# A change to a kernel

A Trainium2 kernel in Tile for eight cores. Each change is traced through the code before it is run; then its result is given, and at the end why.

## The inputs

From the reference program:

~~~python
D_MODEL = 1024
BATCH = 1
SEQ = 256
DEPTH = 2
N_A_LAYERS = DEPTH // 2
N_B_LAYERS = DEPTH - N_A_LAYERS
HEAD_DIM = 64
SB_HEADS = D_MODEL // HEAD_DIM
NSA_HEADS = D_MODEL // HEAD_DIM
NSA_KV_GROUPS = 4
NSA_HPG = NSA_HEADS // NSA_KV_GROUPS
CMP_LEN = 32
CMP_STRIDE = 16
CMP_HIDDEN = 256
SEL_LEN = 64
SEL_TOPK = 16
WINDOW = 512
D_FF = 4 * D_MODEL
ROPE_THETA = 500000.0
ROT_DIM = HEAD_DIM // 4
Q_BLOCK = 128
NORM_EPS = 1e-5
NEG = -1e30
FORCED_SCORE = 1e6
kernel_name = "yoco_stickbreaking_nsa_hybrid"
_drawn_inputs = setup_float32
def setup_float32(seed: int = 0) -> dict:
    key = jax.random.key(0)
    ks = jax.random.split(key, 16)
    f32 = jnp.float32
    def w(k, shape, fan_in):
        return jax.random.normal(k, shape, f32) * fan_in ** -0.5
    x = jax.random.normal(ks[0], (BATCH, SEQ, D_MODEL), f32)
    norm_gain = 1.0 + 0.02 * jax.random.normal(ks[1], (DEPTH, 2, D_MODEL), f32)
    sb_w_qkv = w(ks[2], (N_A_LAYERS, D_MODEL, 3 * SB_HEADS * HEAD_DIM), D_MODEL)
    sb_w_o = w(ks[3], (N_A_LAYERS, SB_HEADS * HEAD_DIM, D_MODEL), SB_HEADS * HEAD_DIM)
    kv_norm = 1.0 + 0.02 * jax.random.normal(ks[4], (D_MODEL,), f32)
    nsa_w_kv = w(ks[5], (D_MODEL, 3 * 2 * NSA_KV_GROUPS * HEAD_DIM), D_MODEL)
    cmp_pos = 0.1 * jax.random.normal(ks[6], (2, CMP_LEN, HEAD_DIM), f32)
    cmp_w1 = w(ks[7], (2, CMP_LEN * HEAD_DIM, CMP_HIDDEN), CMP_LEN * HEAD_DIM)
    cmp_w2 = w(ks[8], (2, CMP_HIDDEN, HEAD_DIM), CMP_HIDDEN)
    nsa_w_q = w(ks[9], (N_B_LAYERS, D_MODEL, NSA_HEADS * HEAD_DIM + 3 * NSA_HEADS), D_MODEL)
    nsa_gate_b = 0.1 * jax.random.normal(ks[10], (N_B_LAYERS, 3 * NSA_HEADS), f32)
    nsa_w_o = w(ks[11], (N_B_LAYERS, NSA_HEADS * HEAD_DIM, D_MODEL), NSA_HEADS * HEAD_DIM)
    mlp_w1 = w(ks[12], (DEPTH, D_MODEL, D_FF), D_MODEL)
    mlp_w2 = w(ks[13], (DEPTH, D_FF, D_MODEL), D_FF)
    final_norm = 1.0 + 0.02 * jax.random.normal(ks[14], (D_MODEL,), f32)
    return {"x": x, "norm_gain": norm_gain, "sb_w_qkv": sb_w_qkv, "sb_w_o": sb_w_o,
            "kv_norm": kv_norm, "nsa_w_kv": nsa_w_kv, "cmp_pos": cmp_pos, "cmp_w1": cmp_w1,
            "cmp_w2": cmp_w2, "nsa_w_q": nsa_w_q, "nsa_gate_b": nsa_gate_b, "nsa_w_o": nsa_w_o,
            "mlp_w1": mlp_w1, "mlp_w2": mlp_w2, "final_norm": final_norm}
def setup_float32(seed=0):
    import zlib
    import numpy as np
    out = dict(_drawn_inputs(seed))
    spreads = {}
    factors = {'kv_norm': 8.0, 'cmp_pos': 3.185, 'nsa_gate_b': 6.347, 'final_norm': 2.868}
    for name, (base, spread) in spreads.items():
        noise = np.random.default_rng([zlib.crc32(name.encode()), seed]).standard_normal(out[name].shape)
        drawn = base * np.exp(spread * noise) if base else spread * noise
        out[name] = __import__('jax').numpy.asarray(drawn.astype(out[name].dtype))
    for name, factor in factors.items():
        out[name] = (out[name] * factor).astype(out[name].dtype)
    return out
def setup_inputs():
    return {k: jnp.asarray(v).astype(jnp.bfloat16) for k, v in setup_float32(0).items()}
~~~

## The kernel

This version passes the check below. Parts that the changes do not touch are left out, as marked.

~~~python
import numpy as np
import ml_dtypes
import concourse.bass as bass
from contextlib import ExitStack
from concourse import mybir
BF = mybir.dt.bfloat16
F32 = mybir.dt.float32
AF = mybir.ActivationFunctionType
ALU = mybir.AluOpType
AX = mybir.AxisListType
GROUPS = [list(range(8))]
EPS = 1e-5
NEG = -1e30
ALL = ("core_a", "core_b", "hbm")
def input_shard_spec():
    return {
        "sb_w_o": (None, None, ALL),
        "nsa_w_o": (None, None, ALL),
        "mlp_w1": (None, None, ALL),
        "mlp_w2": (None, ALL, None),
    }
N_START, N_PX, N_ATT, N_WO, N_UP, N_SUM, N_NSA, N_CMP = 3, 0, 2, 4, 0, 0, 0, 3
def const_tables():
# ... lines 24 to 33 left out
    other = (i + 64) % 128
# ... lines 35 to 37 left out
    m_cmp_q = np.concatenate([m_cmp[:128], m_cmp[128:]], axis=1)
# ... lines 39 to 60 left out
    for p in range(128):
        d = p % 64
        if d < 16:
            cos[p] = np.cos(ang[d % 8])
            sin[p] = np.sin(ang[d % 8]) * (1.0 if d < 8 else -1.0)
    some = np.ones((128, 2))
    some[:, 0] = i >= 31
    same = np.where(i[:, None] % 16 == i[None, :] % 16, 1.0, 0.0)
    return tables, np.concatenate([cos, sin, some], axis=1).astype(np.float32), same.astype(np.float32)
def kernel(tc, ins, outs):
    with ExitStack() as es:
        es.enter_context(tc.manual_schedule())
        build(es, tc, ins, outs[0])
def build(es, tc, ins, out):
    nc = tc.nc
    tables, f32_np, same_np = const_tables()
    W = es.enter_context(tc.sbuf_pool(name="weights", bufs=1))
    S = es.enter_context(tc.sbuf_pool(name="state", bufs=1))
    T = es.enter_context(tc.sbuf_pool(name="temps", bufs=2))
    P = es.enter_context(tc.psum_pool(name="psum", bufs=1))
    def one(name):
        return P.tile([128, 512], F32, tag="one", name=name, bufs=3)
    def two(name):
        return P.tile([128, 2, 512], F32, tag="two", name=name, bufs=2)
    mm = nc.tensor.matmul
    act = nc.scalar.activation
    dve = nc.vector
    pool = nc.gpsimd
    def halves(name, shape, dtype=BF):
        return [S.tile(shape, dtype, name=f"{name}_{t}") for t in range(2)]
    o_all = [halves(f"o_all{l}", [128, 8, 128]) for l in range(2)]
    h_all = [halves(f"h_all{l}", [128, 8, 128]) for l in range(3)]
    s_all = [S.tile([128, 8, 2], F32, name=f"s_all{l}") for l in range(3)]
    y_all = [halves(f"y_all{l}", [128, 8, 128]) for l in range(2)]
    f_all = halves("f_all", [128, 8, 128])
    shared = [t[:] for pair in (*o_all, *h_all, *y_all, s_all, f_all) for t in pair]
    cc = es.enter_context(tc.collective(replica_groups=GROUPS, shared_outs=shared, sems=19))
    sems = iter(cc.sems)
    def gather(dst, src, pat="R p f -> S p R f", **sizes):
        sem = next(sems)
        inc = cc.remote_dma_broadcast_einops(dst, src, remote_sem=sem, repeat=pat, sizes=sizes or None)
        cc.wait_inc(sem, inc, acquire=[dst])
    def a2a(dst, src, pat="R P S F -> S P R F"):
        sem = next(sems)
        inc = cc.remote_dma_broadcast_einops(dst, src, remote_sem=sem, rearrange=pat)
        cc.wait_inc(sem, inc, acquire=[dst])
    gate = [None]
    def dma(dst, src, eng=None):
        i = (eng or nc.sync).dma_start(out=dst, in_=src)
        if gate[0] is not None and eng is None:
            tc.add_manual_dep(
                i.ins, gate[0].ins.name,
                mybir.DependencyInfo(mybir.DependencyClass.Sync, mybir.DependencyReason.DATA),
                reason="keep bulk loads behind the exchange")
            gate[0] = None
        return i
    x_nat = halves("x_nat", [128, 1024])
    xv = ins["x"][0].rearrange("(t p) d -> p t d", p=128)
    C = {}
    cbt = {}
    for name, (a, where) in tables.items():
        cbt[name] = (W.tile(list(a.shape), BF, name="cb_" + name), nc.inline_tensor(a, name="tab_" + name))
        for key, (lo, hi) in where.items():
            C[key] = cbt[name][0][:, lo:hi]
    rows = W.tile([32, 128], BF, name="rows")
    rows2 = W.tile([40, 128], BF, name="rows2")
    rows3 = W.tile([8, 128], BF, name="rows3")
    w_qk = [W.tile([128, 4, 128], BF, name=f"w_qk{i}") for i in range(4)]
    w_v = [W.tile([128, 4, 128], BF, name=f"w_v{h}") for h in range(2)]
    qkv_v = ins["sb_w_qkv"][0].rearrange("(k p) (j c) -> p k j c", p=128, j=3)
    x_sl = S.tile([128, 2, 128], BF, name="x_sl")
    w_o = [W.tile([128, 8, 128], BF, name=f"w_o{l}") for l in range(2)]
    w_1 = [[W.tile([128, 2, 512], BF, name=f"w_1{l}{h}") for h in range(4)] for l in range(2)]
    w_2 = [[W.tile([128, 1024], BF, name=f"w_2{l}{h}") for h in range(4)] for l in range(2)]
    w_kv = [W.tile([128, 8, 128], BF, name=f"w_kv{s}") for s in range(2)]
    w_vv = [W.tile([128, 4, 128], BF, name=f"w_vv{h}") for h in range(2)]
    w_q = [W.tile([128, 4, 128], BF, name=f"w_q{h}") for h in range(2)]
    w_g = W.tile([128, 8, 48], BF, name="w_g")
    w_c1 = [[W.tile([128, 4, 256], BF, name=f"w_c1{c}{i}") for i in range(4)] for c in range(2)]
    w_c2 = W.tile([128, 2, 2, 64], BF, name="w_c2")
    w_c2k = W.tile([128, 2, 2, 64], BF, name="w_c2k")
    gate_b = W.tile([128, 48], BF, name="gate_b")
    cf = W.tile([128, f32_np.shape[1]], F32, name="cf")
    c_f32 = nc.inline_tensor(f32_np, name="tab_f32")
    same = W.tile([128, 128], F32, name="same")
    c_same = nc.inline_tensor(same_np, name="tab_same")
    dma(x_nat[0][:], xv[:, 0, :])
    dma(rows[:], ins["norm_gain"].rearrange("l j (k p) -> (l j k) p", p=128), nc.scalar)
    dma(x_nat[1][:], xv[:, 1, :], nc.scalar)
    pid = nc.sync.partition_id()
    pid_dve = nc.vector.partition_id()
    grp = pid // 2
    nc.scalar.preload_act_table_set("natural_log_exp_and_others")
    def load_wo(l, src):
        dma(w_o[l][:], src.rearrange("(p k) c -> p k c", p=128))
    def load_w1(l, h):
        dma(w_1[l][h][:], ins["mlp_w1"][l].rearrange("(k p) f -> p k f", p=128)[:, 2 * h:2 * h + 2, :])
    def load_w2(l, h):
        dma(w_2[l][h][:], ins["mlp_w2"][l].rearrange("(k p) f -> p k f", p=128)[:, h, :])
    kvv = ins["nsa_w_kv"].rearrange("(k p) (j g d) -> p k j g d", p=128, j=6, g=4)
    def load_kv(slot):
        s, half = divmod(slot, 2)
        jc = (0, 1, 2, 4, 3, 5)[slot]
        src = kvv[:, :, jc, bass.ds(grp, 1), :].squeeze(2)
        cols = slice(half * 64, (half + 1) * 64)
        if s < 2:
            dma(w_kv[s][:, :, cols], src)
        else:
            for h in range(2):
                dma(w_vv[h][:, :, cols], src[:, 4 * h:4 * h + 4, :])
    nqv = ins["nsa_w_q"][0].rearrange("(k p) c -> p k c", p=128)
    c1v = ins["cmp_w1"].rearrange("c (j p) e -> c p j e", p=128)
    def load_c1(h, c):
        dma(w_c1[c][h][:], c1v[c, :, 4 * h:4 * h + 4, :])
# ... lines 175 to 190 left out
    fill_w = S.tile([128, 512], BF, name="fill_w")
    dve.memset(fill_w[:], 0.0)
    fill_p = P.tile([128, 512], F32, tag="fill", name="fill_p", bufs=1)
    def warm(n):
        for _ in range(n):
            mm(fill_p[:], fill_w[:, 0:128], fill_w[:], start=True, stop=True)
    EYE = S.tile([128, 128], BF, name="eye")[:]
    eye32 = S.tile([128, 128], F32, name="eye32")
# ... lines 199 to 202 left out
    C["m_keyrow"] = S.tile([128, 128], BF, name="m_keyrow")[:]
    C["m_qrow"] = S.tile([128, 128], BF, name="m_qrow")[:]
    C["swap"] = S.tile([128, 128], BF, name="swap")[:]
    eps_t = S.tile([128, 1], F32, name="eps_t")
    pool.memset(eps_t[:], EPS)
    eighth_t = S.tile([128, 1], F32, name="eighth_t")
    pool.memset(eighth_t[:], float(np.log(0.125)))
    ones = S.tile([128, 128], BF, name="ones")
    pool.memset(ones[:], 1.0)
    neg_ones = S.tile([128, 128], BF, name="neg_ones")
    pool.memset(neg_ones[:], -1.0)
    va = S.tile([128, 2, 2, 65], BF, name="va")
    pool.memset(va[:], 1.0)
    vcm = S.tile([15, 65], BF, name="vcm")
# ... lines 217 to 228 left out
    g_col = S.tile([128, 40], F32, name="g_col")
    kd = [S.tile([128, 288 + c], BF, name=f"kd{c}") for c in range(2)]
    KR, VR = slice(0, 64), slice(64, 128)
    xT = [halves(f"xT{t}", [128, 4, 128]) for t in range(2)]
    ss = S.tile([128, 2], F32, name="ss")
    junk = T.tile([128, 1024], BF, name="junk")
# ... lines 235 to 248 left out
    Rx = S.tile([128, 2, 256], F32, name="Rx")
    def spread_rows(cols, p):
        for t in range(2):
            mm(p[:, t * 128:(t + 1) * 128], cols[:, t:t + 1].to_broadcast([128, 128]), eye32[:], start=True, stop=True)
    pqk = [one(f"pqk{t}") for t in range(2)]
    warm(N_PX)
    def qk_part(i, t):
        half, j = divmod(i, 2)
        for k in range(4):
            mm(pqk[t][:, j * 128:(j + 1) * 128], w_qk[i][:, k, :], xT[t][half][:, k, :],
               start=i == 0 and k == 0, stop=i == 3 and k == 3)
    prx = one("prx")
    spread_rows(ss, prx)
    lnx = S.tile([128, 256], F32, name="lnx")
# ... lines 263 to 265 left out
    rx = S.tile([128, 2], F32, name="rx")
# ... lines 267 to 290 left out
    for i in range(3):
        shape = [128, 2, 128] if i == 0 else [128, 256]
        for lst, nm_, dt in ((zc, "zc", F32), (ez, "ez", F32), (lz, "lz", F32), (sp, "sp", BF), (at, "at", BF)):
            lst.append(S.tile(shape, dt, name=f"{nm_}{i}"))
# ... lines 295 to 309 left out
    def attend(t, h):
        r = slice(64 * h, 64 * h + 64)
        for s in range(t + 1):
            a = at[0][:, h, :] if t == 0 else at[1 + h][:, s * 128:(s + 1) * 128]
            mm(po[t][r, 0, 0:128], v_sb[s][:, r], a, start=s == 0, stop=s == t)
    for i in range(3):
# ... lines 316 to 321 left out
        else:
            z, p = z1[i - 1], sp[i]
            for s in range(2):
                mm(z[:, s * 128:(s + 1) * 128], C["tri_neg"], p[:, s * 128:(s + 1) * 128], start=False, stop=False,
                   skip_group_check=True)
            mm(z[:, 0:128], neg_ones[:], p[:, 128:256], start=False, stop=True, skip_group_check=True)
        act(at[i][:], zs[i], AF.Exp)
        if i == 1:
            for h in range(2):
                attend(0, h)
    dve.tensor_copy(o_sb[0][:], po[0][:, 0, 0:128])
    gather(o_all[0][0][:], o_sb[0][:], "R (p k) f -> S (R p) k f", k=8)
    for h in range(2):
        attend(1, h)
    gate[0] = dve.tensor_copy(o_sb[1][:], po[1][:, 0, 0:128])
    gather(o_all[0][1][:], o_sb[1][:], "R (p k) f -> S (R p) k f", k=8)
    load_w2(0, 1)
    def fold(eng, w, col):
        g = g_col[:, col:col + 1]
        if eng is act:
            act(w, w, AF.Copy, scale=g)
        else:
            dve.tensor_scalar(w, w, g, None, op0=ALU.mult)
    def fold_w1(l, at_col):
        for k in range(8):
            fold(act if k // 2 == 3 else dve, w_1[l][k // 2][:, k % 2, :], at_col + k)
    fold_w1(0, 8)
    def send_sums(l, hs):
        sqs = halves(f"sqs{l}", [128, 128])
        ps = two(f"ps{l}")
        for t in range(2):
            act(sqs[t][:], hs[t][:], AF.Square)
            mm(ps[:, 0, t:t + 1], sqs[t][:], ones[:, 0:1], start=True, stop=True)
        s = S.tile([128, 2], F32, name=f"sums{l}")
        act(s[:], ps[:, 0, 0:2], AF.Copy)
        gather(s_all[l][:], s[:])
    def log_ms(l):
        tot = S.tile([128, 2], F32, name=f"tot{l}")
        dve.reduce_sum(tot[:], s_all[l][:].rearrange("p r t -> p t r"), axis=AX.X)
        lg = S.tile([128, 2], F32, name=f"lg{l}")
        act(lg[:], tot[:], AF.Ln, scale=1.0 / 1024, bias=eps_t[:])
        return lg
    def out_proj(l, src_all, res, hs, hres, dst):
        ph = [one(f"ph{l}{t}") for t in range(2)]
        ev = None
        for t in range(2):
            if res is None:
                mm(ph[t][:, 0:128], x_sl[:, t, :], EYE, start=True, stop=False)
        warm(N_WO)
        for t in range(2):
            for k in range(8):
                mm(ph[t][:, 0:128], w_o[l][:, k, :], src_all[t][:, k, :], start=res is not None and k == 0, stop=k == 7)
            if res is None:
                ev = dve.tensor_copy(hs[t][:], ph[t][:, 0:128])
            else:
                ev = dve.tensor_add(hs[t][:], ph[t][:, 0:128], res[t][:])
            gather(dst[t][:], hs[t][:])
        if hres is not None:
            for t in range(2):
                dve.tensor_copy(hres[t][:], ph[t][:, 0:128])
        return ev
    res1 = halves("res1", [128, 128], F32)
    hs1 = halves("hs1", [128, 128])
    gate[0] = out_proj(0, o_all[0], None, hs1, res1, h_all[0])
    send_sums(0, hs1)
    load_w2(0, 2)
# ... lines 388 to 400 left out
    g_bf = S.tile([128, 40], BF, name="g_bf")
    dve.tensor_copy(g_bf[:], g_col[:])
    def mlp(l, H, between):
        warm(N_UP)
        a = [S.tile([128, 4, 128], BF, name=f"a_up{l}{t}") for t in range(2)]
        r2c = S.tile([128, 2], F32, name=f"r2c{l}")
        for t in range(2):
            for b in range(2):
# ... lines 409 to 413 left out
                u = T.tile([128, 256], F32, name="u")
# ... lines 415 to 421 left out
        ev = None
        for t in range(2):
# ... lines 424 to 439 left out
            else:
                a2a(y_all[1][t][:].rearrange("p a b -> p (a b)"), y[t][:], "R (S p) f -> S (R p) f")
        return ev
    def fold_kv(s):
        if s == 0:
            for k in range(8):
                fold(dve, w_kv[0][:, k, :], 32 + k)
        else:
            for k in range(0, 8, 2):
                pool.tensor_mul(w_kv[1][:, k:k + 2, :], w_kv[1][:, k:k + 2, :],
                                g_bf[:, 32 + k:34 + k].unsqueeze(2).to_broadcast([128, 2, 128]))
    mlp(0, h_all[0], fold_kv)
    for h in range(2):
# ... lines 453 to 455 left out
    res2 = halves("res2", [128, 128], F32)
    psm = [one(f"psm{t}") for t in range(2)]
    warm(N_SUM)
    for t in range(2):
        for k in range(8):
            mm(psm[t][:, 0:128], y_all[0][t][:, k, :], EYE, start=k == 0, stop=k == 7)
        ev = dve.tensor_add(hs2[t][:], psm[t][:, 0:128], res1[t][:])
        gather(h_all[1][t][:], hs2[t][:])
        gate[0] = ev
        if t == 0:
            load_c1(0, 0)
            warm(3)
    for t in range(2):
        dve.tensor_add(res2[t][:], psm[t][:, 0:128], res1[t][:])
    dma(w_g[:], nqv[:, :, 1024:1072])
    for i in range(1, 8):
        load_c1(i // 2, i % 2)
    dma(w_c2[:], ins["cmp_w2"].rearrange("c (m p) d -> p c m d", p=128))
    load_wo(1, ins["nsa_w_o"][0])
    dma(cbt["e"][0][:], cbt["e"][1][:, :])
    dma(same[:], c_same[:, :])
    for h in range(4):
        load_w1(1, h)
    for h in range(4):
        load_w2(1, h)
    for k in range(4, 8):
        fold(dve, w_vv[1][:, k - 4, :], 32 + k)
    H = h_all[1]
    warm(N_NSA)
    warm(1)
    pKQ = [one(f"pKQ{t}") for t in range(2)]
    pC = one("pC")
    m1 = S.tile([128, 2, 256], BF, name="m1")
    m2 = S.tile([128, 2, 256], BF, name="m2")
    for t in range(2):
        tk = slice(t * 128, (t + 1) * 128)
        for k in range(8):
            mm(pKQ[t][:, 0:128], w_kv[1][:, k, :], H[t][:, k, :], start=k == 0, stop=k == 7)
        if t == 0:
            send_sums(1, hs2)
            for k in range(4):
                fold(act, w_vv[0][:, k, :], 32 + k)
            pool.tensor_mul(w_g[:], w_g[:], g_bf[:, 16:24].unsqueeze(2).to_broadcast([128, 8, 48]))
        for k in range(8):
            mm(pKQ[t][:, 128:256], w_q[k // 4][:, k % 4, :], H[t][:, k, :], start=k == 0, stop=k == 7)
        for m, lo in ((m1, 0), (m2, 256)):
            dve.tensor_mul(m[:, :, tk], pKQ[t][:, 0:256].rearrange("p (a c) -> p a c", a=2),
                           cf[:, lo + t * 128:lo + t * 128 + 128].unsqueeze(1).to_broadcast([128, 2, 128]))
        if t == 0:
            lg = log_ms(1)
            rcol = S.tile([128, 2], F32, name="rcol")
            act(rcol[:], lg[:], AF.Exp, scale=-0.5)
    def kv_part(t):
        for k in range(8):
            mm(pC[:, t * 128:(t + 1) * 128], w_kv[0][:, k, :], H[t][:, k, :], start=k == 0, stop=k == 7)
    kv_part(0)
    pr = two("pr")
    spread_rows(rcol, pr[:, 0, :])
    RR = S.tile([128, 2, 256], F32, name="RR")
    act(RR[:, 0, :], pr[:, 0, 0:256], AF.Copy)
    act(RR[:, 1, :], pr[:, 0, 0:256], AF.Copy, scale=0.125)
    prt = two("prt")
    kq = "p a c -> p (a c)"
    mm(prt[:, 0, :], EYE, m1[:].rearrange(kq), start=True, stop=False)
    mm(prt[:, 0, :], C["perm"], m2[:].rearrange(kq), start=False, stop=True)
    mm(prt[:, 1, 0:256], C["swap"], m1[:, 0, :], start=True, stop=False)
    mm(prt[:, 1, 0:256], C["pswap"], m2[:, 0, :], start=False, stop=True)
    kv_part(1)
    rot = S.tile([128, 2, 256], BF, name="rot")
    kswap = S.tile([128, 256], BF, name="kswap")
    qc = S.tile([128, 256], BF, name="qc")
    krot, qrot = rot[:, 0, :], rot[:, 1, :]
    def qc_part(t):
        dve.tensor_mul(qc[:, t * 128:(t + 1) * 128], pKQ[t][:, 128:256], RR[:, 1, t * 128:(t + 1) * 128])
    qc_part(0)
    dve.tensor_mul(rot[:].rearrange(kq), prt[:, 0, :], RR[:].rearrange(kq))
    dve.tensor_mul(kswap[:], prt[:, 1, 0:256], RR[:, 0, :])
    dve.tensor_mul(kd[0][KR, 0:256], pC[KR, 0:256], RR[KR, 0, :])
    dve.tensor_mul(kd[1][VR, 0:256], pC[VR, 0:256], RR[VR, 0, :])
    act(kd[0][VR, 0:255], kd[0][KR, 1:256], AF.Copy)
    pool.tensor_copy(kd[1][KR, 1:257], kd[1][VR, 0:256])
    qc_part(1)
    pVG = one("pVG")
    def vg_part(t):
        for k in range(8):
            mm(pVG[:, t * 256:t * 256 + 128], H[t][:, k, :], w_vv[k // 4][:, k % 4, :], start=k == 0, stop=k == 7)
        for k in range(8):
            mm(pVG[:, t * 256 + 128:t * 256 + 176], H[t][:, k, :], w_g[:, k, :], start=k == 0, stop=k == 7)
    vg_part(0)
    ge = S.tile([128, 2, 48], F32, name="ge")
    def gates():
        for t in range(2):
            act(va[:, t, :, 0:64], pVG[:, t * 256:t * 256 + 128].rearrange("p (b d) -> p b d", b=2), AF.Copy,
                scale=rcol[:, t:t + 1])
        gx = S.tile([128, 2, 48], F32, name="gx")
        for t in range(2):
            dve.scalar_tensor_tensor(gx[:, t, :], pVG[:, t * 256 + 128:t * 256 + 176], rcol[:, t:t + 1], gate_b[:],
                                     op0=ALU.mult, op1=ALU.add)
        dve.tensor_scalar(gx[:], gx[:], -1.0, 80.0, op0=ALU.mult, op1=ALU.min)
        act(ge[:], gx[:], AF.Exp)
        act(ge[:], ge[:], AF.Ln, bias=1.0)
        act(ge[:], ge[:], AF.Exp, scale=-1.0)
        pool.tensor_scalar(ge[:, 0, 0:16], ge[:, 0, 0:16], cf[:, 512:513], None, op0=ALU.mult)
    for d in range(2):
        pool.tensor_copy(w_c2k[:, :, d, :], w_c2[:, 0, :, :])
    def hidden(ph, piece, c):
        for jj in range(4):
            at_ = 2 * (4 * piece + jj) + c
            for m in range(2):
                mm(ph[c][:, m * 32:m * 32 + 17], w_c1[c][piece][:, jj, m * 128:(m + 1) * 128],
                   kd[c][:, at_:at_ + 257:16], start=piece == 0 and jj == 0 and m == 0,
                   stop=piece == 3 and jj == 3 and m == 1)
    rr = [slice(64 * h, 64 * h + 64) for h in range(2)]
    def keys(g):
        return kswap if g else krot
    nm = []
    def scores(b):
        pS = two("pS")
        for h in range(2):
            mm(pS[:, h, 0:128], EYE, C["m_qrow"], start=True, stop=False)
            mm(pS[:, h, 256:384], EYE, C["m_qrow"], start=False, stop=False)
        for h in range(2):
            mm(pS[:, h, 0:128], qrot[rr[h], 0:128], keys(b)[rr[h], 0:128], start=False, stop=False)
            for s in range(2):
                mm(pS[:, h, 128 + s * 128:256 + s * 128], qrot[rr[h], 128:256],
                   keys(b)[rr[h], s * 128:(s + 1) * 128], start=False, stop=s == 1)
        mx = T.tile([128, 2, 3], F32, name="mx")
        dve.reduce_max(mx[:], pS[:, :, 0:384].rearrange("p h (s k) -> p h s k", s=3), axis=AX.X)
        n = T.tile([128, 2, 2], BF, name="nm")
        dve.tensor_max(mx[:, :, 1:2], mx[:, :, 1:2], mx[:, :, 2:3])
        dve.tensor_scalar(n[:], mx[:, :, 0:2], -1.0, None, op0=ALU.mult)
        nm.append(n)
    pT = []
    def probs(b):
        n = nm[b]
        pX = two("pX")
        for h in range(2):
            mm(pX[:, h, 0:128], EYE, C["m_keyrow"], start=True, stop=False)
            mm(pX[:, h, 256:384], EYE, C["m_keyrow"], start=False, stop=False)
        for h in range(2):
            for t in range(2):
                mm(pX[:, h, t * 128:(t + 1) * 128], keys(b)[rr[h], 0:128], qrot[rr[h], t * 128:(t + 1) * 128],
                   start=False, stop=False)
            mm(pX[:, h, 256:384], keys(b)[rr[h], 128:256], qrot[rr[h], 128:256], start=False, stop=False)
        for h in range(2):
            mm(pX[:, h, 0:128], n[:, h, 0:1].to_broadcast([128, 128]), EYE, start=False, stop=False)
            mm(pX[:, h, 128:256], n[:, h, 1:2].to_broadcast([128, 128]), EYE, start=False, stop=False)
            mm(pX[:, h, 256:384], n[:, h, 1:2].to_broadcast([128, 128]), EYE, start=False, stop=True)
        e = S.tile([128, 2, 384], BF, name=f"pT{b}")
        act(e[:], pX[:, :, 0:384], AF.Exp)
        pT.append(e)
    ph = [one(f"phid{c}") for c in range(2)]
    scores(0)
    scores(1)
    vg_part(1)
    gates()
    for piece in range(4):
        for c in range(2):
            hidden(ph, piece, c)
    hx = S.tile([128, 2, 2, 15], F32, name="hx")
    hy = S.tile([128, 2, 2, 15], F32, name="hy")
    he = S.tile([128, 2, 2, 15], F32, name="he")
    hid = S.tile([128, 2, 2, 15], BF, name="hid")
    k0 = 2.0 * float(np.sqrt(2.0 / np.pi))
    k1 = k0 * 0.044715
    low = float(min(r.real for r in np.roots([k1, 0.0, k0, 80.0]) if abs(r.imag) < 1e-9))
    cm = [(c, m) for m in range(2) for c in range(2)]
    for c, m in cm:
        dve.tensor_scalar(hx[:, c, m, :], ph[c][:, m * 32:m * 32 + 15], ph[c][:, m * 32 + 16:m * 32 + 17], low,
                          op0=ALU.add, op1=ALU.max)
    dve.tensor_mul(hy[:], hx[:], hx[:])
    dve.scalar_tensor_tensor(hy[:], hy[:], k0 / k1, hx[:], op0=ALU.add, op1=ALU.mult)
    act(he[:], hy[:], AF.Exp, scale=-k1)
    probs(0)
    probs(1)
    dve.tensor_scalar(he[:], he[:], 1.0, None, op0=ALU.add)
    dve.reciprocal(he[:], he[:])
    dve.tensor_mul(hid[:], he[:], hx[:])
    warm(N_CMP)
    pkc = one("pkc")
    for m in range(2):
        mm(pkc[:, 0:15], w_c2k[:, m, :, :].rearrange("p a d -> p (a d)"), hid[:, 0, m, :], start=m == 0, stop=m == 1)
    for m in range(2):
        mm(pkc[0:15, 64:128], hid[:, 1, m, :], w_c2[:, 1, m, :], start=m == 0, stop=m == 1)
    pov = two("pov")
    for t in range(2):
        for g in range(2):
            for h in range(2):
                o = (2 * (h if g == 0 else 1 - h) + h) * 65
                for s in range(t + 1):
                    mm(pov[:, t, o:o + 65], pT[g][:, h, (t + s) * 128:(t + s + 1) * 128],
                       va[:, s, h if g == 0 else 1 - h, :], start=s == 0, stop=s == t)
    kcm = S.tile([128, 15], BF, name="kcm")
    dve.tensor_copy(kcm[:], pkc[:, 0:15])
    act(vcm[:, 0:64], pkc[0:15, 64:128], AF.Copy)
    pSc = [one(f"pSc{h}") for h in range(2)]
    for h in range(2):
        for t in range(2):
            mm(pSc[h][:, t * 16:t * 16 + 15], EYE, C["m_cmp_q"][:, t * 15:(t + 1) * 15], start=t == 0, stop=False)
    for t in range(2):
        for h in range(2):
            mm(pSc[h][:, t * 16:t * 16 + 15], qc[rr[h], t * 128:(t + 1) * 128], kcm[rr[h], :], start=False, stop=t == 1)
    mxc = S.tile([128, 2, 2], F32, name="mxc")
    nmc = S.tile([128, 2, 2], BF, name="nmc")
    for h in range(2):
        dve.reduce_max(mxc[:, h, :], pSc[h][:, 0:32].rearrange("p (s k) -> p s k", s=2)[:, :, 0:15], axis=AX.X)
    dve.tensor_scalar(nmc[:], mxc[:], -1.0, None, op0=ALU.mult)
    pXc = two("pXc")
    for h in range(2):
        mm(pXc[0:15, h, 0:256], EYE[0:15, 0:15], C["m_cmp_t"], start=True, stop=False)
    for h in range(2):
        mm(pXc[0:15, h, 0:256], kcm[rr[h], :], qc[rr[h], :], start=False, stop=False)
    for t in range(2):
        for h in range(2):
            mm(pXc[0:15, h, t * 128:(t + 1) * 128], nmc[:, h, t:t + 1].to_broadcast([128, 15]), EYE,
               start=False, stop=t == 1)
    o_sb1 = halves("o_sb1", [128, 128])
    gv = ge[:].rearrange("p t (b h) -> p t b h", b=3)[:, :, :, bass.ds(pid_dve * 2, 2)]
    pv_ = pov[:, :, 0:260].rearrange("p t (b h d) -> p t b h d", b=2, h=2)
    den = S.tile([128, 2, 2, 2], F32, name="den")
    dve.reciprocal(den[:], pv_[:, :, :, :, 64])
    dve.tensor_mul(den[:], den[:], gv[:, :, 1:3, :])
    of = halves("of", [128, 2, 2, 64])
    for t in range(2):
        dve.tensor_mul(of[t][:], pv_[:, t, :, :, 0:64], den[:, t, :, :].unsqueeze(3).to_broadcast([128, 2, 2, 64]))
    pcv = one("pcv")
    pcvv = pcv[:, 0:260].rearrange("p (t h d) -> p t h d", t=2, h=2)
    warm(1)
    pCc = halves("pCc", [15, 2, 128])
    for t in range(2):
        act(pCc[t][:], pXc[0:15, :, t * 128:(t + 1) * 128], AF.Exp)
        for h in range(2):
            mm(pcvv[:, t, h, :], pCc[t][:, h, :], vcm[:], start=True, stop=True)
    warm(1)
    denc = S.tile([128, 2, 2], F32, name="denc")
    dve.reciprocal(denc[:], pcvv[:, :, :, 64])
    dve.tensor_mul(denc[:], denc[:], gv[:, :, 0, :])
    for t in range(2):
        ofc = S.tile([128, 2, 64], BF, name=f"ofc{t}")
        dve.tensor_mul(ofc[:], pcvv[:, t, :, 0:64], denc[:, t, :].unsqueeze(2).to_broadcast([128, 2, 64]))
        oT = one(f"oT{t}")
        for b in range(2):
            mm(oT[:, 0:128], of[t][:, b, :, :].rearrange("p h d -> p (h d)"), EYE, start=b == 0, stop=False)
        mm(oT[:, 0:128], ofc[:].rearrange("p h d -> p (h d)"), EYE, start=False, stop=True)
        act(o_sb1[t][:], oT[:, 0:128], AF.Copy)
        gather(o_all[1][t][:], o_sb1[t][:], "R (p k) f -> S (R p) k f", k=8)
    fold_w1(1, 24)
    hs3 = halves("hs3", [128, 128])
    out_proj(1, o_all[1], res2, hs3, None, h_all[2])
    send_sums(2, hs3)
    H = h_all[2]
    def between1(t):
        dve.tensor_copy(hz[t][:].rearrange("p (k c) -> p k c", c=144)[:, :, 0:16], H[t][:, :, bass.ds(pid_dve * 16, 16)])
    mlp(1, H, between1)
    g_fin = S.tile([128, 128], F32, name="g_fin")
    pgf = two("pgf")
    mm(pgf[:, 0, 0:128], C["spread"][0:8, :], rows3[:], start=True, stop=True)
    act(g_fin[:], pgf[:, 0, 0:128], AF.Copy)
    fin = [one(f"fin{t}") for t in range(2)]
    for t in range(2):
        for k in range(8):
            mm(fin[t][:, 0:128], hz[t][:, k * 128:(k + 1) * 128], EYE, start=k == 0, stop=False)
    fj = halves("fj", [128, 128], F32)
    fss = halves("fss", [128, 1], F32)
    fs = halves("fs", [128, 1], F32)
    fo = halves("fo", [128, 128])
    for t in range(2):
        ya = y_all[1][t][:].rearrange("p a b -> p (a b)")
        for e in range(8):
            mm(fin[t][:, 0:128], C["place"][:, 112 - 16 * e:240 - 16 * e], ya[:, e * 128:(e + 1) * 128],
               start=False, stop=e == 7)
    pf = [two(f"pf{t}") for t in range(2)]
    for t in range(2):
        act(fj[t][:], fin[t][:, 0:128], AF.Square, accum_out=fss[t][:])
        mm(pf[t][:, 0, 0:1], same[:], fss[t][:], start=True, stop=True)
    for t in range(2):
        act(fs[t][:], pf[t][:, 0, 0:1], AF.Ln, scale=1.0 / 1024, bias=eps_t[:])
# ... lines 733 to 738 left out
~~~

## The check

Each version is built for the chip and then run in the instruction-level simulator with its race detector on. The run must end, and the outputs must be finite and agree with the reference within bounds. A version can fail by a data race, a semaphore race, a deadlock, NaN or inf, wrong values, a read of memory that it has not written, or a refusal by the build. The simulator fills memory that was never written with NaN and refuses most reads of bytes that still belong to an earlier tile. Tile gives a tile its slot at its first write; tiles of one tag take their slots in the order in which the code first writes them, while other ready work may be reordered; a deadlock over slots is found when the kernel is built.

## Change 1, to the kernel above

~~~diff
--- before.py
+++ after.py
@@ -90,7 +90,8 @@
         return [S.tile(shape, dtype, name=f"{name}_{t}") for t in range(2)]
     o_all = [halves(f"o_all{l}", [128, 8, 128]) for l in range(2)]
     h_all = [halves(f"h_all{l}", [128, 8, 128]) for l in range(3)]
-    s_all = [S.tile([128, 8, 2], F32, name=f"s_all{l}") for l in range(3)]
+    s_all = [S.tile([8, 256], BF, name="s_all1") if l == 1 else S.tile([128, 8, 2], F32, name=f"s_all{l}")
+             for l in range(3)]
     y_all = [halves(f"y_all{l}", [128, 8, 128]) for l in range(2)]
     f_all = halves("f_all", [128, 8, 128])
     shared = [t[:] for pair in (*o_all, *h_all, *y_all, s_all, f_all) for t in pair]
@@ -138,7 +139,7 @@
     w_g = W.tile([128, 8, 48], BF, name="w_g")
     w_c1 = [[W.tile([128, 4, 256], BF, name=f"w_c1{c}{i}") for i in range(4)] for c in range(2)]
     w_c2 = W.tile([128, 2, 2, 64], BF, name="w_c2")
-    w_c2k = W.tile([128, 2, 2, 64], BF, name="w_c2k")
+    w_ck = S.tile([128, 2, 128], BF, name="w_ck")
     gate_b = W.tile([128, 48], BF, name="gate_b")
     cf = W.tile([128, f32_np.shape[1]], F32, name="cf")
     c_f32 = nc.inline_tensor(f32_np, name="tab_f32")
@@ -351,10 +352,18 @@
         ps = two(f"ps{l}")
         for t in range(2):
             act(sqs[t][:], hs[t][:], AF.Square)
-            mm(ps[:, 0, t:t + 1], sqs[t][:], ones[:, 0:1], start=True, stop=True)
-        s = S.tile([128, 2], F32, name=f"sums{l}")
-        act(s[:], ps[:, 0, 0:2], AF.Copy)
-        gather(s_all[l][:], s[:])
+            if l == 1:
+                mm(ps[0:1, 0, t * 128:(t + 1) * 128], ones[:, 0:1], sqs[t][:], start=True, stop=True)
+            else:
+                mm(ps[:, 0, t:t + 1], sqs[t][:], ones[:, 0:1], start=True, stop=True)
+        if l == 1:
+            s = S.tile([1, 256], BF, name="sums1")
+            act(s[:], ps[0:1, 0, 0:256], AF.Copy)
+            gather(s_all[l][:], s[:], "R p f -> S (R p) f")
+        else:
+            s = S.tile([128, 2], F32, name=f"sums{l}")
+            act(s[:], ps[:, 0, 0:2], AF.Copy)
+            gather(s_all[l][:], s[:])
     def log_ms(l):
         tot = S.tile([128, 2], F32, name=f"tot{l}")
         dve.reduce_sum(tot[:], s_all[l][:].rearrange("p r t -> p t r"), axis=AX.X)
@@ -467,17 +476,17 @@
             warm(3)
     for t in range(2):
         dve.tensor_add(res2[t][:], psm[t][:, 0:128], res1[t][:])
-    dma(w_g[:], nqv[:, :, 1024:1072])
+    dma(w_c2[:], ins["cmp_w2"].rearrange("c (m p) d -> p c m d", p=128))
     for i in range(1, 8):
         load_c1(i // 2, i % 2)
-    dma(w_c2[:], ins["cmp_w2"].rearrange("c (m p) d -> p c m d", p=128))
+        if i == 3:
+            dma(w_g[:], nqv[:, :, 1024:1072])
     load_wo(1, ins["nsa_w_o"][0])
     dma(cbt["e"][0][:], cbt["e"][1][:, :])
     dma(same[:], c_same[:, :])
     for h in range(4):
         load_w1(1, h)
-    for h in range(4):
-        load_w2(1, h)
+    load_w2(1, 0)
     for k in range(4, 8):
         fold(dve, w_vv[1][:, k - 4, :], 32 + k)
     H = h_all[1]
@@ -495,76 +504,82 @@
             send_sums(1, hs2)
             for k in range(4):
                 fold(act, w_vv[0][:, k, :], 32 + k)
-            pool.tensor_mul(w_g[:], w_g[:], g_bf[:, 16:24].unsqueeze(2).to_broadcast([128, 8, 48]))
         for k in range(8):
             mm(pKQ[t][:, 128:256], w_q[k // 4][:, k % 4, :], H[t][:, k, :], start=k == 0, stop=k == 7)
-        for m, lo in ((m1, 0), (m2, 256)):
+        for m, at_ in ((m1, 0), (m2, 256)):
             dve.tensor_mul(m[:, :, tk], pKQ[t][:, 0:256].rearrange("p (a c) -> p a c", a=2),
-                           cf[:, lo + t * 128:lo + t * 128 + 128].unsqueeze(1).to_broadcast([128, 2, 128]))
-        if t == 0:
-            lg = log_ms(1)
-            rcol = S.tile([128, 2], F32, name="rcol")
-            act(rcol[:], lg[:], AF.Exp, scale=-0.5)
+                           cf[:, at_ + t * 128:at_ + t * 128 + 128].unsqueeze(1).to_broadcast([128, 2, 128]))
     def kv_part(t):
         for k in range(8):
             mm(pC[:, t * 128:(t + 1) * 128], w_kv[0][:, k, :], H[t][:, k, :], start=k == 0, stop=k == 7)
+    q_raw = S.tile([128, 256], F32, name="q_raw")
+    k_raw = S.tile([128, 256], F32, name="k_raw")
+    def q_part(t):
+        act(q_raw[:, t * 128:(t + 1) * 128], pKQ[t][:, 128:256], AF.Copy)
+    pr = two("pr")
+    mm(pr[:, 0, 0:256], ones[0:8, :], s_all[1][:], start=True, stop=True)
+    for t in range(2):
+        mm(pr[:, 1, t:t + 1], s_all[1][:, t * 128:(t + 1) * 128], ones[0:8, 0:1], start=True, stop=True)
+    q_part(0)
+    lgr = S.tile([128, 256], F32, name="lgr")
+    RR = S.tile([128, 2, 256], F32, name="RR")
+    act(lgr[:], pr[:, 0, 0:256], AF.Ln, scale=1.0 / 1024, bias=eps_t[:])
+    act(RR[:, 0, :], lgr[:], AF.Exp, scale=-0.5)
+    act(RR[:, 1, :], lgr[:], AF.Exp, scale=-0.5, bias=eighth_t[:])
+    q_part(1)
+    rcol = S.tile([128, 2], F32, name="rcol")
+    act(rcol[:], pr[:, 1, 0:2], AF.Ln, scale=1.0 / 1024, bias=eps_t[:])
+    act(rcol[:], rcol[:], AF.Exp, scale=-0.5)
     kv_part(0)
-    pr = two("pr")
-    spread_rows(rcol, pr[:, 0, :])
-    RR = S.tile([128, 2, 256], F32, name="RR")
-    act(RR[:, 0, :], pr[:, 0, 0:256], AF.Copy)
-    act(RR[:, 1, :], pr[:, 0, 0:256], AF.Copy, scale=0.125)
+    pVG = one("pVG")
+    def v_part(t):
+        for k in range(8):
+            mm(pVG[:, t * 256:t * 256 + 128], H[t][:, k, :], w_vv[k // 4][:, k % 4, :], start=k == 0, stop=k == 7)
+    def g_part(t):
+        for k in range(8):
+            mm(pVG[:, t * 256 + 128:t * 256 + 176], H[t][:, k, :], w_g[:, k, :], start=k == 0, stop=k == 7)
+    v_part(0)
     prt = two("prt")
     kq = "p a c -> p (a c)"
     mm(prt[:, 0, :], EYE, m1[:].rearrange(kq), start=True, stop=False)
     mm(prt[:, 0, :], C["perm"], m2[:].rearrange(kq), start=False, stop=True)
+    kv_part(1)
     mm(prt[:, 1, 0:256], C["swap"], m1[:, 0, :], start=True, stop=False)
     mm(prt[:, 1, 0:256], C["pswap"], m2[:, 0, :], start=False, stop=True)
-    kv_part(1)
     rot = S.tile([128, 2, 256], BF, name="rot")
     kswap = S.tile([128, 256], BF, name="kswap")
     qc = S.tile([128, 256], BF, name="qc")
     krot, qrot = rot[:, 0, :], rot[:, 1, :]
-    def qc_part(t):
-        dve.tensor_mul(qc[:, t * 128:(t + 1) * 128], pKQ[t][:, 128:256], RR[:, 1, t * 128:(t + 1) * 128])
-    qc_part(0)
+    pool.tensor_mul(qc[:], q_raw[:], RR[:, 1, :])
     dve.tensor_mul(rot[:].rearrange(kq), prt[:, 0, :], RR[:].rearrange(kq))
-    dve.tensor_mul(kswap[:], prt[:, 1, 0:256], RR[:, 0, :])
+    act(k_raw[:], prt[:, 1, 0:256], AF.Copy)
+    pool.tensor_mul(kswap[:], k_raw[:], RR[:, 0, :])
     dve.tensor_mul(kd[0][KR, 0:256], pC[KR, 0:256], RR[KR, 0, :])
     dve.tensor_mul(kd[1][VR, 0:256], pC[VR, 0:256], RR[VR, 0, :])
-    act(kd[0][VR, 0:255], kd[0][KR, 1:256], AF.Copy)
-    pool.tensor_copy(kd[1][KR, 1:257], kd[1][VR, 0:256])
-    qc_part(1)
-    pVG = one("pVG")
-    def vg_part(t):
-        for k in range(8):
-            mm(pVG[:, t * 256:t * 256 + 128], H[t][:, k, :], w_vv[k // 4][:, k % 4, :], start=k == 0, stop=k == 7)
-        for k in range(8):
-            mm(pVG[:, t * 256 + 128:t * 256 + 176], H[t][:, k, :], w_g[:, k, :], start=k == 0, stop=k == 7)
-    vg_part(0)
+    dve.tensor_copy(kd[0][VR, 0:255], kd[0][KR, 1:256])
+    dve.tensor_copy(kd[1][KR, 1:257], kd[1][VR, 0:256])
     ge = S.tile([128, 2, 48], F32, name="ge")
-    def gates():
+    gx = S.tile([128, 2, 48], F32, name="gx")
+    def values():
         for t in range(2):
             act(va[:, t, :, 0:64], pVG[:, t * 256:t * 256 + 128].rearrange("p (b d) -> p b d", b=2), AF.Copy,
                 scale=rcol[:, t:t + 1])
-        gx = S.tile([128, 2, 48], F32, name="gx")
-        for t in range(2):
-            dve.scalar_tensor_tensor(gx[:, t, :], pVG[:, t * 256 + 128:t * 256 + 176], rcol[:, t:t + 1], gate_b[:],
-                                     op0=ALU.mult, op1=ALU.add)
-        dve.tensor_scalar(gx[:], gx[:], -1.0, 80.0, op0=ALU.mult, op1=ALU.min)
+        for t in range(2):
+            act(gx[:, t, :], pVG[:, t * 256 + 128:t * 256 + 176], AF.Copy, scale=rcol[:, t:t + 1])
+        pool.tensor_add(gx[:], gx[:], gate_b[:].unsqueeze(1).to_broadcast([128, 2, 48]))
+        pool.tensor_scalar(gx[:], gx[:], -1.0, 80.0, op0=ALU.mult, op1=ALU.min)
+    def gates():
         act(ge[:], gx[:], AF.Exp)
         act(ge[:], ge[:], AF.Ln, bias=1.0)
         act(ge[:], ge[:], AF.Exp, scale=-1.0)
         pool.tensor_scalar(ge[:, 0, 0:16], ge[:, 0, 0:16], cf[:, 512:513], None, op0=ALU.mult)
-    for d in range(2):
-        pool.tensor_copy(w_c2k[:, :, d, :], w_c2[:, 0, :, :])
     def hidden(ph, piece, c):
         for jj in range(4):
             at_ = 2 * (4 * piece + jj) + c
             for m in range(2):
-                mm(ph[c][:, m * 32:m * 32 + 17], w_c1[c][piece][:, jj, m * 128:(m + 1) * 128],
-                   kd[c][:, at_:at_ + 257:16], start=piece == 0 and jj == 0 and m == 0,
-                   stop=piece == 3 and jj == 3 and m == 1)
+                mm(ph[:, c, m, 0:17], w_c1[c][piece][:, jj, m * 128:(m + 1) * 128],
+                   kd[c][:, at_:at_ + 257:16], start=piece == 0 and jj == 0 and m == 0 and c == 0,
+                   stop=piece == 3 and jj == 3 and m == 1 and c == 1)
     rr = [slice(64 * h, 64 * h + 64) for h in range(2)]
     def keys(g):
         return kswap if g else krot
@@ -604,14 +619,28 @@
         e = S.tile([128, 2, 384], BF, name=f"pT{b}")
         act(e[:], pX[:, :, 0:384], AF.Exp)
         pT.append(e)
-    ph = [one(f"phid{c}") for c in range(2)]
+    pqw = one("pqw")
+    ph = one("phid")[:, 0:128].rearrange("p (c m w) -> p c m w", c=2, m=2)
+    qw = [S.tile([128, 2, 256], BF, name=f"qw{h}") for h in range(2)]
+    def key_weights():
+        for m in range(2):
+            for h in range(2):
+                mm(pqw[rr[h], m * 128:(m + 1) * 128], w_c2[:, 0, m, :], EYE, start=True, stop=True)
+        act(w_ck[:], pqw[:, 0:256].rearrange("p (m f) -> p m f", m=2), AF.Copy)
+    def query_weights(h):
+        for m in range(2):
+            mm(pqw[:, m * 256:(m + 1) * 256], w_ck[rr[h], m, :], qc[rr[h], :], start=True, stop=True)
+        act(qw[h][:], pqw[:].rearrange("p (m f) -> p m f", m=2), AF.Copy)
+    key_weights()
     scores(0)
+    query_weights(0)
+    pool.tensor_mul(w_g[:], w_g[:], g_bf[:, 16:24].unsqueeze(2).to_broadcast([128, 8, 48]))
     scores(1)
-    vg_part(1)
-    gates()
     for piece in range(4):
         for c in range(2):
             hidden(ph, piece, c)
+        if piece == 1:
+            query_weights(1)
     hx = S.tile([128, 2, 2, 15], F32, name="hx")
     hy = S.tile([128, 2, 2, 15], F32, name="hy")
     he = S.tile([128, 2, 2, 15], F32, name="he")
@@ -619,24 +648,40 @@
     k0 = 2.0 * float(np.sqrt(2.0 / np.pi))
     k1 = k0 * 0.044715
     low = float(min(r.real for r in np.roots([k1, 0.0, k0, 80.0]) if abs(r.imag) < 1e-9))
-    cm = [(c, m) for m in range(2) for c in range(2)]
-    for c, m in cm:
-        dve.tensor_scalar(hx[:, c, m, :], ph[c][:, m * 32:m * 32 + 15], ph[c][:, m * 32 + 16:m * 32 + 17], low,
-                          op0=ALU.add, op1=ALU.max)
+    dve.tensor_copy(hy[:, :, :, 0:1], ph[:, :, :, 16:17])
+    dve.tensor_tensor(hx[:], ph[:, :, :, 0:15], hy[:, :, :, 0:1].to_broadcast([128, 2, 2, 15]), op=ALU.add)
+    dve.tensor_scalar(hx[:], hx[:], low, None, op0=ALU.max)
     dve.tensor_mul(hy[:], hx[:], hx[:])
     dve.scalar_tensor_tensor(hy[:], hy[:], k0 / k1, hx[:], op0=ALU.add, op1=ALU.mult)
     act(he[:], hy[:], AF.Exp, scale=-k1)
     probs(0)
-    probs(1)
     dve.tensor_scalar(he[:], he[:], 1.0, None, op0=ALU.add)
     dve.reciprocal(he[:], he[:])
-    dve.tensor_mul(hid[:], he[:], hx[:])
-    warm(N_CMP)
-    pkc = one("pkc")
+    dve.tensor_mul(hid[:], hx[:], he[:])
+    v_part(1)
+    for t in range(2):
+        g_part(t)
+    values()
+    pSc = one("pSc")
+    psc = pSc[:, 0:64].rearrange("p (h t k) -> p h t k", h=2, t=2)
+    for h in range(2):
+        for t in range(2):
+            mm(psc[:, h, t, 0:15], EYE, C["m_cmp_q"][:, t * 15:(t + 1) * 15], start=h == 0 and t == 0, stop=False)
+    for h in range(2):
+        for t in range(2):
+            for m in range(2):
+                mm(psc[:, h, t, 0:15], qw[h][:, m, t * 128:(t + 1) * 128], hid[:, 0, m, :], start=False,
+                   stop=h == 1 and t == 1 and m == 1)
+    mxc = S.tile([128, 2, 2], F32, name="mxc")
+    nmc = S.tile([128, 2, 2], BF, name="nmc")
+    dve.reduce_max(mxc[:], psc[:, :, :, 0:15], axis=AX.X)
+    dve.tensor_scalar(nmc[:], mxc[:], -1.0, None, op0=ALU.mult)
+    pvc = one("pvc")
     for m in range(2):
-        mm(pkc[:, 0:15], w_c2k[:, m, :, :].rearrange("p a d -> p (a d)"), hid[:, 0, m, :], start=m == 0, stop=m == 1)
-    for m in range(2):
-        mm(pkc[0:15, 64:128], hid[:, 1, m, :], w_c2[:, 1, m, :], start=m == 0, stop=m == 1)
+        mm(pvc[0:15, 0:64], hid[:, 1, m, :], w_c2[:, 1, m, :], start=m == 0, stop=m == 1)
+    act(vcm[:, 0:64], pvc[0:15, 0:64], AF.Copy)
+    gates()
+    probs(1)
     pov = two("pov")
     for t in range(2):
         for g in range(2):
@@ -645,26 +690,12 @@
                 for s in range(t + 1):
                     mm(pov[:, t, o:o + 65], pT[g][:, h, (t + s) * 128:(t + s + 1) * 128],
                        va[:, s, h if g == 0 else 1 - h, :], start=s == 0, stop=s == t)
-    kcm = S.tile([128, 15], BF, name="kcm")
-    dve.tensor_copy(kcm[:], pkc[:, 0:15])
-    act(vcm[:, 0:64], pkc[0:15, 64:128], AF.Copy)
-    pSc = [one(f"pSc{h}") for h in range(2)]
-    for h in range(2):
-        for t in range(2):
-            mm(pSc[h][:, t * 16:t * 16 + 15], EYE, C["m_cmp_q"][:, t * 15:(t + 1) * 15], start=t == 0, stop=False)
-    for t in range(2):
-        for h in range(2):
-            mm(pSc[h][:, t * 16:t * 16 + 15], qc[rr[h], t * 128:(t + 1) * 128], kcm[rr[h], :], start=False, stop=t == 1)
-    mxc = S.tile([128, 2, 2], F32, name="mxc")
-    nmc = S.tile([128, 2, 2], BF, name="nmc")
-    for h in range(2):
-        dve.reduce_max(mxc[:, h, :], pSc[h][:, 0:32].rearrange("p (s k) -> p s k", s=2)[:, :, 0:15], axis=AX.X)
-    dve.tensor_scalar(nmc[:], mxc[:], -1.0, None, op0=ALU.mult)
     pXc = two("pXc")
     for h in range(2):
         mm(pXc[0:15, h, 0:256], EYE[0:15, 0:15], C["m_cmp_t"], start=True, stop=False)
     for h in range(2):
-        mm(pXc[0:15, h, 0:256], kcm[rr[h], :], qc[rr[h], :], start=False, stop=False)
+        for m in range(2):
+            mm(pXc[0:15, h, 0:256], hid[:, 0, m, :], qw[h][:, m, :], start=False, stop=False)
     for t in range(2):
         for h in range(2):
             mm(pXc[0:15, h, t * 128:(t + 1) * 128], nmc[:, h, t:t + 1].to_broadcast([128, 15]), EYE,
@@ -697,8 +728,11 @@
         for b in range(2):
             mm(oT[:, 0:128], of[t][:, b, :, :].rearrange("p h d -> p (h d)"), EYE, start=b == 0, stop=False)
         mm(oT[:, 0:128], ofc[:].rearrange("p h d -> p (h d)"), EYE, start=False, stop=True)
-        act(o_sb1[t][:], oT[:, 0:128], AF.Copy)
+        ev = act(o_sb1[t][:], oT[:, 0:128], AF.Copy)
         gather(o_all[1][t][:], o_sb1[t][:], "R (p k) f -> S (R p) k f", k=8)
+    gate[0] = ev
+    for h in range(1, 4):
+        load_w2(1, h)
     fold_w1(1, 24)
     hs3 = halves("hs3", [128, 128])
     out_proj(1, o_all[1], res2, hs3, None, h_all[2])
~~~

### Trace

1. The hunks, in diff order.
 - `s_all[1]` becomes a bf16 `[8, 256]` shared tile.
 - `w_c2k` is replaced by `w_ck`, `[128, 2, 128]`.
 - `send_sums(1)` makes a `[1, 256]` row and gathers it with `"R p f -> S (R p) f"`.
 - Loads of `w_c2` and `w_g` swap places; `load_w2(1, 1..3)` moves behind a gate.
 - `log_ms(1)` gives way to matmuls into both banks of `pr`. `q_raw`, `k_raw` and `lgr` are new; `qc` and `kswap` move to gpsimd; the `kd` shifted copies move to VectorE.
 - `vg_part` splits into `v_part`/`g_part`, `gates` into `values`/`gates`.
 - `phid` becomes one tile; `pqw`, `qw`, `pSc`, `pvc` join tag `one`; `pkc` and `kcm` go.
 - `pXc` uses `hid` and `qw`.

2. Is the row of sums the right quantity? In `out_proj` and `psm`, PSUM is [feature, token], so `hs2[t]` is 128 features by 128 tokens. `mm(ps[0:1, 0, t * 128:...], ones[:, 0:1], sqs[t][:])` has K=128, M=1, N=128: a sum over features per token. For t=0 columns 0..127, for t=1 columns 128..255. The second `start=True` clears bits, not data, as the Trainium skill's PSUM page states, so columns 0..127 survive. ACT copies the 256 columns just written.

3. Who fills `s_all[1]`? Rank R sends one partition and the destination `(R p)` with p=1 is partition R: rows 0, 3 and 7 come from ranks 0, 3 and 7, and all eight rows are filled. `cc.wait_inc(..., acquire=[dst])` stands before the reads. One semaphore per `gather`, as before, so the 19 still suffice. The shared list takes `t[:]` of any shape.

4. Do the `pr` matmuls give the same norms? Bank 0: `ones[0:8, :]` against `[8, 256]` gives the rank total of each token on all 128 partitions. Bank 1: `s_all[1][:, t*128:...]` as stationary against `ones[0:8, 0:1]` gives [token, 1] in column t. Both operands are bf16 and start at partition 0. `RR[:, 0]` is exp(-0.5 ln(ms+eps)); `RR[:, 1]` adds ln 0.125 through `eighth_t`, which `pool.memset(eighth_t[:], float(np.log(0.125)))` writes. Rounding eight partial sums to bf16 moves the norm by about 0.1 percent, comparable to one bf16 rounding. With four selection blocks of 64 and `SEL_TOPK` 16, no choice of blocks can flip.

5. Can `pVG` wait for itself? Tag `one` has three slots. `pKQ0`, `pKQ1`, `pC` take them, and `pVG` is first written by `v_part(0)`. It needs `pKQ0` released, whose last reader is now `q_part(0)` on ACT, with the t=0 multiplies on VectorE. Both precede `v_part(0)` in code and neither needs a later TensorE instruction. `qc` reads `q_raw`, so no late reader holds `pKQ`.

6. The rest of tag `one`: `pqw` takes the slot after `pKQ1` (last reader `q_part(1)`), `phid` the slot after `pC` (last readers the two `kd` multiplies). `pSc` needs one of `pqw`, `pVG`, `phid`; `query_weights(1)`, `values()` and the `hx` lines all precede it. `pvc` follows likewise, then `pcv` and `oT0`, `oT1` after `reduce_max` and the `vcm` copy. Tag `two`: `ps1`, `pr`, `prt`, `pS` twice, `pX0`, `pX1`, `pov`, `pXc`. The third, `prt`, needs `ps1` read by ACT; the first `pS` needs the `rcol` read; `pov` needs the exp of `probs(0)`; `pXc` that of `probs(1)`. Each is earlier work, so no cycle forms.

7. Do the merged accumulation groups lose partial sums? In `hidden` only piece 0, jj 0, m 0, c 0 starts. Its clear covers the bank; the first writes at c=0,m=1 (offset 32), c=1,m=0 (64) and c=1,m=1 (96) find clear bits and overwrite. A middle trip, piece 2, adds; the last stops. In between, `query_weights(1)` writes another bank. `psc` starts once at h=0,t=0; the other three mask writes overwrite, then qw terms add, eight in all. `pVG` uses a start for each region, but each accumulation finishes before the next start: `v_part(0)`, `v_part(1)`, `g_part(0)`, `g_part(1)`.

8. Is the folded key algebra right? `key_weights`: stationary `w_c2[:, 0, m, :]` [128, 64] with `EYE` gives W2 transposed at partitions 0..63 and again at 64..127. `query_weights(h)`: stationary `w_ck[rr[h], m, :]` [64, 128], moving `qc[rr[h], :]` [64, 256], both from one start partition, fills `m*256` to `m*256+256` of a 512-column bank. Then `qw[h][:, m, t*128:...]` against `hid[:, 0, m, :]` gives [token, 15], the former product. `pXc` uses the same two operands swapped, [15, 256], in bank h, after the start by the mask. The shift by `nmc` matches these scores.

9. Row tiles meeting in one bank: the PSUM page warns that different row tiles may not write one bank together. `query_weights(0)` uses rows 0..63 and `query_weights(1)` rows 64..127 of the array, both into `pqw`. Between them stands `act(qw[h][:], pqw[:]...)`, which the second must await before overwriting.

10. `hx`: `hy[:, :, :, 0:1]` takes column 16, then one PSUM input and one SBUF input are added. That respects the one-PSUM-input rule. Columns 15 and 17..31 are never read. `hy` is rewritten only after that.

11. Shifted copies: `dve.tensor_copy(kd[0][VR, 0:255], kd[0][KR, 1:256])` has one input, at quadrant 0, output at quadrant 2. The VectorE hang rule concerns two SBUF inputs; this has one, and the page's held model counts the start quadrants of an input and an output separately. Is column 255 of `kd[0][VR]` read? `at_` is even for c=0 and the step is 16, so only even columns are read. For c=1 odd columns are read; KR gets 1..256 and VR 0..255. The position columns beyond are written in left-out lines that the diff leaves alone.

12. Gpsimd operands: `q_raw`, `k_raw`, `RR`, `gx`, `gate_b`, `w_g` are all SBUF, so its PSUM ban is kept; ACT evacuates `pKQ`, `prt` and `pVG` first. `gx` has both halves written before the add, and `gates()` follows `values()`. `w_g` is loaded, then scaled by the moved `pool.tensor_mul`, then read by `g_part`.

13. Gates: after t=1, `gate[0] = ev` passes to the `w_c2` load, the next sync DMA. The later `gate[0] = ev` holds the ACT copy into `o_sb1[1]`; `load_w2(1, 1)` consumes it. That copy needs nothing from `w_2`. `mlp(1)`, partly left out, reads `w_2` after these loads in code. PSUM stays at 3 + 4 + 1 banks; SBUF grows by about 5 KiB per partition.

14. No fault was found. The riskiest new access is the cross-rank write of single rows into `s_all[1]`; its pattern covers all eight rows and `cc.wait_inc(sem, inc, acquire=[dst])` orders it before the `pr` matmuls. Builder limits on a one-partition broadcast and the VectorE partition shift leave a small doubt. The forecast is a pass.

Verdict before the run: it passes the check (chance of passing: 77 in 100).

### Result

The version passed the check.

## Why change 1 passed

A near version produced NaN or inf:

~~~text
concourse.bass_interp.WorkerFailure: Worker process crashed during simulation: 1 (exit code 1), 2 (exit code 1), 3 (exit code 1), 4 (exit code 1), 5 (exit code 1), 6 (exit code 1), 7 (exit code 1), 8 (exit code 1)
Worker 1 raised bass_rust.NonfiniteError: dt.float32@hy_951_set:[[60, 128], [1, 60]]_acted has 765 nonfinite elements, 9.9609375%
(The other workers' errors are in this exception's `raised`, and on stderr.)
~~~

From that version to this one:

~~~diff
--- before.py
+++ after.py
@@ -648,12 +648,15 @@
     k0 = 2.0 * float(np.sqrt(2.0 / np.pi))
     k1 = k0 * 0.044715
+    low = float(min(r.real for r in np.roots([k1, 0.0, k0, 80.0]) if abs(r.imag) < 1e-9))
     dve.tensor_copy(hy[:, :, :, 0:1], ph[:, :, :, 16:17])
     dve.tensor_tensor(hx[:], ph[:, :, :, 0:15], hy[:, :, :, 0:1].to_broadcast([128, 2, 2, 15]), op=ALU.add)
+    dve.tensor_scalar(hx[:], hx[:], low, None, op0=ALU.max)
     dve.tensor_mul(hy[:], hx[:], hx[:])
     dve.scalar_tensor_tensor(hy[:], hy[:], k0 / k1, hx[:], op0=ALU.add, op1=ALU.mult)
     act(he[:], hy[:], AF.Exp, scale=-k1)
     probs(0)
-    dve.tensor_scalar(he[:], he[:], 1e30, 1.0, op0=ALU.min, op1=ALU.add)
-    dve.tensor_tensor(hid[:], hx[:], he[:], op=ALU.divide)
+    dve.tensor_scalar(he[:], he[:], 1.0, None, op0=ALU.add)
+    dve.reciprocal(he[:], he[:])
+    dve.tensor_mul(hid[:], hx[:], he[:])
     v_part(1)
     for t in range(2):
~~~

The place that could most easily break is the compressed branch's activation. The change splits the old fused add-and-max into a `tensor_tensor` add and a separate clamp, `dve.tensor_scalar(hx[:], hx[:], low, None, op0=ALU.max)`.

`low` is the real root of k1·x³ + k0·x + 80. At that value, about -9.7, `act(he[:], hy[:], AF.Exp, scale=-k1)` receives exponent 80 and gives about 5.5e34, which is finite in fp32. Adding 1.0, the reciprocal and the product with `hx` then stay finite.

The near version lacks that clamp. Below roughly -10 the exponent passes about 88.7 and the exponential overflows. Its `ALU.min` with 1e30 acts on `he` only after the activation has run. The message names `hy` with the suffix `_acted` and counts 765 nonfinite of 128 × 60 = 7680 values, 9.96 percent. The only `act` that reads `hy` is this exponential, and of the lines that differ only the clamp comes before it; the cube itself is far from fp32's limit.

The deciding rule comes from the check and the message: nonfinite values on the way fail, even where a later instruction would bound them. What the chip makes of the near version was not run.

The trace in hindsight. The forecast was right, but the trace never examined the clamp: step 10 treats the `hx` lines only for operands and overwrite order, so the pass rests on other checks.

Step 1: "`qw`, `pSc`, `pvc` join tag `one`". False for `qw`, which is `S.tile(...)` in SBUF; `pSc` was already under `one`. "Loads of `w_c2` and `w_g` swap places" is also inexact: `w_c2` takes the old place of `w_g`, but `w_g` goes inside the `load_c1` loop, after `i == 3`, and not to the old place of `w_c2` after the loop. The list of hunks also leaves out the split of the `hx` line.

Step 13: "SBUF grows by about 5 KiB". `q_raw`, `k_raw` and `lgr` add 3072 bytes, `qw` 2048, `sums1` about 504 and `s_all1` 448, less some 46 for tiles removed: about 5.9 KiB before padding.

The run settles step 14's doubts for the builder and simulator: the one-partition broadcast and the VectorE partition shift were accepted. Steps 11 and 13 rested partly on left-out lines.

To carry over. When a fused add-and-max before an exponential is split or rewritten, check that a bound still acts on the input and keeps the exponent within fp32 range. In this check a bound on the output comes too late.
